# A change to a kernel

A Trainium2 kernel in Tile. Each change is traced through the code before it is run; then its result is given, and at the end why.

## The inputs

From the reference program:

~~~python
D_MODEL = 1024
BATCH = 1
SEQ = 1024
DEPTH = 1
D_MIX = D_MODEL
HEAD_DIM = 64
ATTN_WIDTH = D_MIX // 2
CONV_WIDTH = D_MIX - ATTN_WIDTH
N_HEADS = ATTN_WIDTH // HEAD_DIM
N_KV_HEADS = 2
GQA_GROUP = N_HEADS // N_KV_HEADS
KV_WIDTH = N_KV_HEADS * HEAD_DIM
N_CONV_GROUPS = CONV_WIDTH // HEAD_DIM
WINDOW = 128
CONV_K = 3
IN_WIDTH = ATTN_WIDTH + 2 * KV_WIDTH + 3 * CONV_WIDTH
N_KEYS = 128
N_EXPERTS = N_KEYS * N_KEYS
PEER_HEADS = 8
PEER_TOPK = 16
D_KEY = 256
D_HALF = D_KEY // 2
PEER_CHUNK = 128
EPS = 1e-6
NEG = -1e30
kernel_name = "hybrid_swa_sink_shortconv_peer_adaln"
_drawn_inputs = setup_inputs
def setup_inputs(seed: int = 0) -> dict:
    key = jax.random.key(seed)
    ks = jax.random.split(key, 20)
    D = D_MODEL
    f32 = jnp.float32
    return {
        "x": jax.random.normal(ks[0], (BATCH, SEQ, D), f32),
        "c": jax.random.normal(ks[1], (BATCH, D), f32),
        "w_ada": jax.random.normal(ks[2], (D, 6 * D), f32) * D ** -0.5,
        "b_ada": jax.random.normal(ks[3], (6 * D,), f32) * 0.02,
        "norm1_g": 1.0 + 0.02 * jax.random.normal(ks[4], (D,), f32),
        "w_in": jax.random.normal(ks[5], (D, IN_WIDTH), f32) * D ** -0.5,
        "b_in": jax.random.normal(ks[6], (IN_WIDTH,), f32) * 0.02,
        "attn_sinks": jax.random.normal(ks[7], (N_HEADS,), f32) * 0.5,
        "conv_w": jax.random.normal(ks[8], (CONV_K, CONV_WIDTH), f32) * CONV_K ** -0.5,
        "attn_out_g": 1.0 + 0.02 * jax.random.normal(ks[9], (ATTN_WIDTH,), f32),
        "conv_out_g": 1.0 + 0.02 * jax.random.normal(ks[10], (CONV_WIDTH,), f32),
        "w_out": jax.random.normal(ks[11], (D_MIX, D), f32) * D_MIX ** -0.5,
        "b_out": jax.random.normal(ks[12], (D,), f32) * 0.02,
        "norm2_g": 1.0 + 0.02 * jax.random.normal(ks[13], (D,), f32),
        "w_query": jax.random.normal(ks[14], (D, PEER_HEADS * D_KEY), f32) * D ** -0.5,
        "peer_keys1": jax.random.normal(ks[15], (PEER_HEADS, N_KEYS, D_HALF), f32) * D_HALF ** -0.5,
        "peer_keys2": jax.random.normal(ks[16], (PEER_HEADS, N_KEYS, D_HALF), f32) * D_HALF ** -0.5,
        "peer_u": jax.random.normal(ks[17], (N_EXPERTS, D), f32) * D ** -0.5,
        "peer_v": jax.random.normal(ks[18], (N_EXPERTS, D), f32) * PEER_HEADS ** -0.5,
        "final_g": 1.0 + 0.02 * jax.random.normal(ks[19], (D,), f32),
    }
def setup_inputs(seed=0):
    import zlib
    import numpy as np
    out = dict(_drawn_inputs(seed))
    spreads = {}
    factors = {'norm1_g': 2.99,
     'b_in': 2.671,
     'attn_sinks': 173.701,
     'attn_out_g': 14.636,
     'conv_out_g': 14.258,
     'b_out': 10.459,
     'norm2_g': 10.682,
     'final_g': 21.519}
    for name, (base, spread) in spreads.items():
        noise = np.random.default_rng([zlib.crc32(name.encode()), seed]).standard_normal(out[name].shape)
        drawn = base * np.exp(spread * noise) if base else spread * noise
        out[name] = __import__('jax').numpy.asarray(drawn.astype(out[name].dtype))
    for name, factor in factors.items():
        out[name] = (out[name] * factor).astype(out[name].dtype)
    return out
~~~

## The kernel

This version passes the check below. Parts that the changes do not touch are left out, as marked.

~~~python
from contextlib import ExitStack
from itertools import chain
import concourse.bass as bass
import concourse.tile as tile
from concourse import mybir
from concourse.masks import make_identity
from concourse._compat import with_exitstack
F32 = mybir.dt.float32
F32R = mybir.dt.float32r
BF16 = mybir.dt.bfloat16
I32 = mybir.dt.int32
U32 = mybir.dt.uint32
AF = mybir.ActivationFunctionType
ALU = mybir.AluOpType
PSUM = bass.MemoryType.PSUM
P = 128
T = 1024
D = 1024
NT = T // P
NC = D // P
NK = 128
EPS = 1e-6
NEG = -1e30
LOW = -3.0e38
SPARSE = [2, 6, 7]
DENSE = [0, 1, 3, 4, 5]
DENSE_CH = [(0, 3), (3, 2)]
GROUPS = [[0, 1, 2], [3, 4, 5], [6, 7]]
ND = len(DENSE)
WD = ND * P
TG = 32
NTG = WD // TG
CB = 4
SPREAD = 0.96
ROWS = (3, 7)
VRAW = 3
RATE_F = {("p", 1): 0.3, ("q", 1): 0.0, ("p", 2): 0.1, ("q", 2): 0.0}
RATE_G = {("p", 1): 0.65, ("q", 1): 0.0, ("p", 2): 1.25, ("q", 2): 0.4}
PACED = {mybir.EngineType.DVE, mybir.EngineType.Pool}
ORDERED = {mybir.EngineType.PE, mybir.EngineType.DVE, mybir.EngineType.Activation, mybir.EngineType.Pool, mybir.EngineType.SP}
V_BADA = 0
V_BIN = 48
V_N1 = 66
V_N2 = 74
V_MG = 82
V_CW = 90
V_C = 102
V_BO = 110
V_NCOL = 118
B_K = 4
class Beside:
    def __init__(self, gen):
        self.gen, self.due, self.done = gen, 0.0, 0
    def run(self, cost, rate):
        self.due += cost * rate
        while self.due >= 1.0 and self.gen is not None:
            self.due -= 1.0
            self.done += 1
            if next(self.gen, None) is None:
                self.gen = None
    def rest(self):
        while self.gen is not None:
            self.run(1.0, 1.0)
@with_exitstack
def block_kernel(
    ctx: ExitStack,
    tc: tile.TileContext,
    x: bass.AP,
    vecs: bass.AP,
    w_ada: bass.AP,
    b_ada: bass.AP,
    w_in: bass.AP,
    sinks: bass.AP,
    w_out: bass.AP,
    norm2_g: bass.AP,
# ... lines 76 to 82 left out
):
    nc = tc.nc
    cst = ctx.enter_context(tc.tile_pool(name="cst", bufs=1))
    dr = ctx.enter_context(tc.tile_pool(name="dr", bufs=1, space=bass.MemoryType.DRAM))
    ident = cst.tile([P, P], F32, name="ident")
    make_identity(nc, ident)
    eps = cst.tile([P, 1], F32, name="eps")
    nc.vector.memset(eps, EPS)
    vec = cst.tile([P, V_NCOL], F32, name="vec")
    nc.sync.dma_start(vec, vecs)
    sink = cst.tile([P, 8], F32, name="sink")
    nc.sync.dma_start(sink, sinks.partition_broadcast(P))
    sc = cst.tile([P, NC], F32, name="sc")
    nc.scalar.activation(sc, vec[:, V_C : V_C + NC], AF.Silu)
    acol = cst.tile([P, 48], F32, name="acol")
    A1 = cst.tile([P, NC], F32, name="A1")
    A2 = cst.tile([P, NC], F32, name="A2")
    gb = cst.tile([P, NC], F32, name="gb")
    zc = cst.tile([P, 4, 2], F32, name="zc")
    nc.vector.memset(zc, 0.0)
    hDH = cst.tile([P, NC, WD], F32R, name="hDH")
    hDL = cst.tile([P, NC, WD], F32R, name="hDL")
    x1_d = [dr.tile([P, D], F32, name=f"x1d{i}") for i in range(NT)]
    h2_d = {i: dr.tile([P, D], F32, name=f"h2d{i}") for i in SPARSE}
    a2_d = dr.tile([1, D], F32, name="a2_d")
    g2_d = dr.tile([1, D], F32, name="g2_d")
    s2_d = dr.tile([1, D], F32, name="s2_d")
    G_d = dr.tile([NTG, P, NK * TG], F32, name="G_d")
    idx = {}
    gates = {}
    def rms_rstd(srcs, dst, junk, name):
        n = len(srcs)
        ss = cst.tile([P, n], F32, tag="ss", name=f"ss_{name}", bufs=2)
        for i, s in enumerate(srcs):
            nc.scalar.activation(junk, s, AF.Square, accum_out=ss[:, i : i + 1])
        rt = cst.tile([P, n], F32, tag="rt", name=f"rt_{name}", bufs=2)
        nc.scalar.activation(rt, ss, AF.Sqrt, scale=1.0 / D, bias=eps)
        nc.vector.reciprocal(dst, rt)
    def top16(vals, v, ix):
        nc.vector.max(v[:, 0:8], vals)
        nc.vector.max_index(ix[:, 0:8], v[:, 0:8], vals)
        nc.vector.match_replace(vals, v[:, 0:8], vals, LOW)
        nc.vector.max(v[:, 8:16], vals)
        nc.vector.max_index(ix[:, 8:16], v[:, 8:16], vals)
    gp = ctx.enter_context(tc.tile_pool(name="gp", bufs=ROWS[0]))
    gs = ctx.enter_context(tc.tile_pool(name="gs", bufs=1))
    slx = ExitStack()
    with ExitStack() as fctx:
        sl_ = slx.enter_context(tc.tile_pool(name="sl", bufs=1, side="right"))
        fs = fctx.enter_context(tc.tile_pool(name="fs", bufs=1))
        pctx = ExitStack()
        ps_a = pctx.enter_context(tc.tile_pool(name="ps_a", bufs=4, space=PSUM, reuse_waits="tile"))
        ps_t = pctx.enter_context(tc.tile_pool(name="ps_t", bufs=4, space=PSUM, reuse_waits="tile"))
        def bank(which, name):
            return (ps_a if which == "a" else ps_t).tile([P, 512], F32, tag="b", name=name)
        NS = 1 + max(len(g) for g in GROUPS)
        kT = fs.tile([P, NS * P], F32, name="kT")
        vt = fs.tile([P, NS, P], F32, name="vt")
        mask = fs.tile([P, 2 * P], F32, name="mask")
# ... lines 142 to 148 left out
        sel = fs.tile([P, 7, 14], F32, name="sel")
# ... lines 150 to 153 left out
        selT = fs.tile([14, 7, P], F32, name="selT")
        for i in range(7):
            pt = bank("t", f"selT_ps{i}")
            nc.tensor.transpose(pt[:14, :P], sel[:, i, :], ident)
            nc.vector.tensor_copy(selT[:, i, :], pt[:14, :P])
        iota4 = sl_.tile([P, NK, 4], BF16, name="iota4")
        nc.gpsimd.iota(
            iota4, pattern=[[1, NK], [0, 4]], base=0, channel_multiplier=0, allow_small_or_imprecise_dtypes=True
        )
        class Weights:
            def __init__(self):
                self.src = [(w_in, k) for k in range(18)] + [(w_out, k) for k in range(NC)]
                self.src += [(w_query, k) for k in range(16)]
                self.src *= len(GROUPS)
                self.at, self.ready = 0, []
            def load(self):
# ... lines 170 to 174 left out
                raw = fs.tile([P, NC, P], F32, tag="wraw", name=f"raw_{name}", bufs=2)
                nc.sync.dma_start(raw.rearrange("p c j -> p (c j)"), dram[k])
                for q in range(2):
                    src = raw[:, q * (NC // 2) : (q + 1) * (NC // 2), :]
                    H = fs.tile([P, NC // 2, P], F32R, tag="wH", name=f"H_{name}_{q}", bufs=4)
                    L = fs.tile([P, NC // 2, P], F32R, tag="wL", name=f"L_{name}_{q}", bufs=4)
                    nc.scalar.copy(H, src)
                    nc.gpsimd.tensor_tensor(L, src, H.bitcast(F32), op=ALU.subtract)
                    self.ready.append((H, L))
            def take(self):
                if not self.ready:
                    self.load()
                hl = [self.ready.pop(0), self.ready.pop(0)]
                self.load()
                return hl
        weights = Weights()
        def fp_small(name):
            return cst.tile([P, 48], F32, tag="hc", name=name)
        class Front:
            def __init__(self, tiles, chunks, hH, hL, key):
                self.tiles, self.hH, self.hL, self.fp, self.key = tiles, hH, hL, None, key
                self.n = len(tiles)
                self.W = self.n * P
                self.chunks = [(a * P, n * P, a, n) for a, n in chunks]
                self.weights = weights
                self.cost = sum(24 * (w / 2350.0 + 0.014) for _, w, _, _ in self.chunks)
            def tmp(self, name):
                return self.fp.tile([P, self.W + 2], F32, tag="t", name=name, bufs=5)
            def sq(self, name):
                return self.fp.tile([P, 512], F32, tag="s", name=name, bufs=4)
            def big(self, name):
                return self.fp.tile([P, 8 * self.W], F32, tag="big", name=name, bufs=2)
            def lin(self, name):
                parts = self.weights.take()
                res = []
                for o, w, a, n in self.chunks:
                    ps = bank("a", f"lin_{self.key}{name}_{a}")
                    k = 0
                    for q, (H, L) in enumerate(parts):
                        for wt, h in ((H, self.hH), (H, self.hL), (L, self.hH)):
                            for c in range(NC // 2):
# ... lines 216 to 219 left out
                                k += 1
                    res.append((slice(o, o + w), ps[:, :w], a, n))
                return res
            def put(self, c, hf, o=0, beside=False):
                sl = slice(o, o + hf.shape[1])
                if c % 2 or beside:
                    nc.scalar.copy(self.hH[:, c, sl], hf)
                else:
                    nc.vector.tensor_copy(self.hH[:, c, sl], hf)
                sub = nc.gpsimd if beside else nc.vector
                sub.tensor_tensor(self.hL[:, c, sl], hf, self.hH[:, c, sl].bitcast(F32), op=ALU.subtract)
# ... lines 231 to 247 left out
            def rows_norm(self, dst, xb, rstd):
                for i in range(self.n):
                    if i % 2:
                        nc.vector.tensor_scalar(dst[:, i, :], xb[:, i, :], rstd[:, i : i + 1], None, op0=ALU.mult)
                    else:
                        nc.scalar.activation(dst[:, i, :], xb[:, i, :], AF.Copy, scale=rstd[:, i : i + 1])
            def first_norm(self, by=None, xb=None, hT=None):
                xb = (by or self).load_x(f"xa{self.key}", self, xb)
                yield
                rstd1 = cst.tile([P, self.n], F32, tag=f"rstd1_{self.n}", name=f"rstd1_{self.key}", bufs=2)
# ... lines 258 to 270 left out
            def put_all(self):
                for c in range(NC):
                    self.put(c, self.hT[:, c, :], 0, True)
            def load_x(self, name, of=None, xb=None):
                of = of or self
                if xb is None:
                    xb = self.big(f"{name}{self.key}")[:, : 8 * of.W].rearrange("p (a d) -> p a d", d=D)
                for j, i in enumerate(of.tiles):
                    nc.sync.dma_start(xb[:, j, :], x[i * P : (i + 1) * P, :])
                return xb
            def att_scores(self, j, qo):
# ... lines 282 to 286 left out
                def small(tag):
                    return cst.tile([P, 8], F32, tag=tag, name=f"{tag}{i}", bufs=2)
                mx = small("mx")
                S = []
# ... lines 291 to 336 left out
            def att_out(self, j, qo, S):
# ... lines 338 to 340 left out
                for kv in range(2):
                    for half in halves:
# ... lines 343 to 350 left out
                        pT = self.fp.tile([P, 512], F32, tag="pT", name=f"pTs{i}_{kv}{half}", bufs=2)
# ... lines 352 to 360 left out
            def head_norm(self, mixr, m0, m1):
# ... lines 362 to 386 left out
                hr = self.fp.tile([16, W], F32, tag="hr", name=f"hr{key}{m0}")
# ... lines 388 to 395 left out
            def run(self, prev=0, extra=None, modulate1=None, after=None):
# ... lines 397 to 484 left out
                ss8 = cst.tile([P, n, NC], F32, tag="ss8", name=f"ss8_{key}")
                for m in range(NC):
# ... lines 487 to 489 left out
                    for sl, ps, a, nn in res:
# ... lines 491 to 502 left out
                        for i in range(n):
                            junk = gs.tile([P, P], BF16, tag="junk", name=f"junk2{key}_{m}_{i}")
# ... lines 505 to 508 left out
                rstd2 = cst.tile([P, n], F32, tag="rstd2", name=f"rstd2_{key}")
                ss2 = cst.tile([P, n], F32, tag="ss2", name=f"ss2_{key}")
# ... lines 511 to 531 left out
                for hs in range(16):
                    for _ in range(0 if hs < 2 or hs == 15 else 2 if hs >= 9 else 1):
                        next(pre, None)
                    ky = fs.tile([P, P], F32, tag="key", name=f"key{key}_{hs}", bufs=2)
                    nc.sync.dma_start(ky, keysT[hs])
                    qq = self.tmp(f"qqs{key}_{hs}")
                    S = self.tmp(f"Sk{key}_{hs}")
# ... lines 539 to 556 left out
                    for j, i in enumerate(self.tiles):
                        if hs == 0:
                            tb[i] = sl_.tile([P, 2, 16, 8], BF16, tag="tb", name=f"tb{i}", bufs=ND)
                        if s == 0:
                            tvs[j] = sl_.tile([P, 2, 16], F32, tag=f"tv{j}", name=f"tv{i}_{h}", bufs=2)
                        ti = sl_.tile([P, 16], U32, tag="ti", name=f"ti{i}_{hs}", bufs=4)
# ... lines 563 to 568 left out
        def pairs_head(i, h, tv):
            if h == 0:
                scv[i] = sl_.tile([P, 8, 16], F32, tag="scv", name=f"scv{i}", bufs=ND)
                ci[i] = sl_.tile([P, 8, 16], U32, tag="ci", name=f"ci{i}", bufs=ND)
            cand = sl_.tile([P, 80], F32, tag="cand", name=f"cand{i}_{h}", bufs=2)
# ... lines 574 to 583 left out
        def select(i):
            sc_ = scv[i]
            if i in SPARSE:
                gt = cst.tile([P, P], F32, tag="gates", name=f"gates{i}", bufs=len(SPARSE))
            else:
                gt = sl_.tile([P, P], F32, tag="gatesd", name=f"gates{i}")
# ... lines 590 to 592 left out
            gsu = sl_.tile([P, 8], F32, tag="gs", name=f"gs{i}")
# ... lines 594 to 599 left out
            cu = sl_.tile([P, P], U32, tag="cu", name=f"cu{i}")
            nc.vector.tensor_copy(cu.rearrange("p (k h) -> p k h", h=8), ci[i].rearrange("p h k -> p k h"))
            t0 = sl_.tile([P, P], U32, tag="t0", name=f"t0_{i}")
            nc.vector.tensor_scalar(t0, cu, 56.0, None, op0=ALU.add)
            nc.vector.tensor_scalar(t0, t0, 3, None, op0=ALU.logical_shift_right)
            fa = sl_.tile([P, P], F32, tag="fa", name=f"fa{i}")
            nc.vector.tensor_scalar(fa, t0, 8.0, 0.0, op0=ALU.subtract, op1=ALU.max)
            t1 = sl_.tile([P, P], F32, tag="t1", name=f"t1_{i}")
            nc.vector.tensor_scalar(t1, cu, 72.0, 0.0, op0=ALU.subtract, op1=ALU.max)
            ca = sl_.tile([P, P], BF16, tag="ca", name=f"ca{i}")
# ... lines 610 to 614 left out
            cb = sl_.tile([P, P], BF16, tag="cb", name=f"cb{i}")
# ... lines 616 to 618 left out
            for s, cc in ((0, ca), (1, cb)):
                e = sl_.tile([P, P], F32, tag=f"e{s}", name=f"e{i}{s}")
                for q in range(2):
                    sl = slice(64 * q, 64 * q + 64)
                    eq = sl_.tile([P, 16, 64], BF16, tag="eq", name=f"eq{i}{s}{q}")
# ... lines 624 to 639 left out
        def ada_acc(fp, n):
            acc = fp.tile([P, 512], F32, tag="adaacc", name=f"adaacc{n}", bufs=2)
            for q in range(4):
                w = fp.tile([P, D], F32, tag="wada", name=f"wada{n}_{q}", bufs=6).rearrange("p (k f) -> p k f", k=2)
# ... lines 644 to 653 left out
        def ada_col(n, acc):
            pt = bank("t", f"ada_c{n}")
            for j in range(4):
                nc.tensor.matmul(pt[:, j : j + 1], acc[:, j * P : (j + 1) * P], ones[:, 0:1], start=True, stop=True)
            nc.vector.tensor_add(
                acol[:, 4 * n : 4 * n + 4], pt[:, 0:4], vec[:, V_BADA + 4 * n : V_BADA + 4 * n + 4]
            )
        def ada_row(fp, n, acc, dst):
            pb = bank("t", f"ada_b{n}")
            nc.tensor.matmul(pb, ones, acc, start=True, stop=True)
            nc.sync.dma_start(dst, b_ada[n * 512 : n * 512 + 512].partition_broadcast(P))
            nc.vector.tensor_add(dst, dst, pb)
        def modulate1(fp, at_two):
            for n in range(4):
                ada_col(n, ada_acc(fp, n))
                if n == 1:
                    at_two()
            nc.vector.scalar_tensor_tensor(
                A1, acol[:, 8:16], 1.0, vec[:, V_N1 : V_N1 + NC], op0=ALU.add, op1=ALU.mult
            )
        def ada_rest(fp, n):
# ... lines 675 to 678 left out
            if n == 5:
                nc.vector.tensor_mul(gb, acol[:, 16:24], vec[:, V_BO : V_BO + NC])
            elif n in (6, 7):
                r = fp.tile([P, 512], F32, tag="adar", name=f"adar{n}", bufs=2)
                ada_row(fp, n, acc, r)
                nc.sync.dma_start(s2_d[:, hs], r[0:1, :])
            elif n in (8, 9):
                r = fp.tile([P, 512], F32, tag="adar", name=f"adar{n}", bufs=2)
                ada_row(fp, n, acc, r)
                n2 = fp.tile([P, 512], F32, tag="adaacc", name=f"n2_{n}", bufs=2)
                nc.sync.dma_start(n2, norm2_g[hs].partition_broadcast(P))
                nc.vector.scalar_tensor_tensor(r, r, 1.0, n2, op0=ALU.add, op1=ALU.mult)
                nc.sync.dma_start(a2_d[:, hs], r[0:1, :])
                if n == 9:
                    nc.vector.scalar_tensor_tensor(
                        A2, acol[:, 32:40], 1.0, vec[:, V_N2 : V_N2 + NC], op0=ALU.add, op1=ALU.mult
                    )
            elif n >= 10:
                r = fp.tile([P, 512], F32, tag="adar", name=f"adar{n}", bufs=2)
                ada_row(fp, n, acc, r)
                nc.sync.dma_start(g2_d[:, hs], r[0:1, :])
        def dense_gates(gg, tiles):
            for i in tiles:
                yield from dense_gates1(gg, i)
        def dense_gates1(gg, i):
            e1, e2 = yield from select(i)
            pt = bank("t", f"eT{i}")
            for k, s in enumerate((e1, e2, gates[i])):
                nc.tensor.transpose(pt[:, k * P : (k + 1) * P], s, ident)
            eT = gg.tile([P, 2, P], BF16, tag="eT", name=f"eT{i}", bufs=1)
            gT = gg.tile([P, P], F32, tag="gT", name=f"gT{i}", bufs=1)
            nc.scalar.copy(eT.rearrange("p a b -> p (a b)"), pt[:, : 2 * P])
            nc.scalar.copy(gT, pt[:, 2 * P : 3 * P])
            tg0 = DENSE.index(i) * (P // TG)
            pend = []
            for tg in range(P // TG):
                stg = gg.tile([P, NK, TG], F32, tag="stg", name=f"stg{i}_{tg}", bufs=2)
                for q in range(TG // 4):
                    t0 = tg * TG + q * 4
                    oh2 = gg.tile([P, 4, NK], F32, tag="oh2", name=f"oh2_{i}_{t0}", bufs=3)
                    nc.vector.tensor_tensor(
                        oh2,
                        iota4.rearrange("p e t -> p t e"),
                        eT[:, 1, t0 : t0 + 4].unsqueeze(2).to_broadcast([P, 4, NK]),
                        op=ALU.is_equal,
                    )
                    oh1 = gg.tile([P, NK, 4], BF16, tag="oh1", name=f"oh1_{i}_{t0}", bufs=2)
                    nc.vector.tensor_tensor(
                        oh1, iota4, eT[:, 0, t0 : t0 + 4].unsqueeze(1).to_broadcast([P, NK, 4]), op=ALU.is_equal
                    )
                    og = gg.tile([P, 4, NK], F32, tag="og", name=f"og_{i}_{t0}", bufs=3)
                    if q % 3 == 2:
                        for k in range(4):
                            nc.scalar.activation(
                                og[:, k, :], oh1[:, :, k], AF.Copy, scale=gT[:, t0 + k : t0 + k + 1]
                            )
                    else:
                        nc.gpsimd.tensor_tensor(
                            og,
                            oh1.rearrange("p e t -> p t e"),
                            gT[:, t0 : t0 + 4].unsqueeze(2).to_broadcast([P, 4, NK]),
                            op=ALU.mult,
                        )
                    if pend:
                        pend.pop()()
                    def matmuls(oh2=oh2, og=og, stg=stg, tg=tg, q=q):
                        ps = bank("t", f"G{i}_{tg}_{q}")
                        for k in range(4):
                            nc.tensor.matmul(
                                ps[:, k * NK : (k + 1) * NK], oh2[:, k, :], og[:, k, :], start=True, stop=True
                            )
                        nc.scalar.copy(
                            stg[:, :, q * 4 : q * 4 + 4].rearrange("p e t -> p t e"),
                            ps.rearrange("p (t e) -> p t e", t=4),
                        )
                        if q == TG // 4 - 1:
                            nc.sync.dma_start(G_d[tg0 + tg], stg.rearrange("p e t -> p (e t)"))
                    pend.append(matmuls)
                    yield 1.2
            pend.pop()()
        rows_in = [gp] * ROWS[0]
        made = []
        def row(name):
            pool = rows_in[len(made) % len(rows_in)]
            made.append(name)
            return pool.tile([P, D], F32, tag="row", name=name, bufs=rows_in.count(pool))
        def finish(i, acc):
            def load(name, src):
                t = row(f"{name}{i}")
                nc.sync.dma_start(t, src)
                return t
            g2 = load("g2", g2_d[0].partition_broadcast(P))
            yield
            yield
# ... lines 773 to 778 left out
            nc.vector.tensor_tensor(acc, acc, xr, op=ALU.add)
            fg = load("fg", final_g.partition_broadcast(P))
            yield
            ss = cst.tile([P, 1], F32, tag="ssf", name=f"ssf{i}", bufs=2)
            nc.scalar.activation(xr, acc, AF.Square, accum_out=ss)
            nc.scalar.activation(ss, ss, AF.Sqrt, scale=1.0 / D, bias=eps)
            yield
            yield
            r = cst.tile([P, 1], F32, tag="rf", name=f"rf{i}", bufs=2)
            nc.vector.reciprocal(r, ss)
            nc.vector.scalar_tensor_tensor(xr, acc, r, fg, op0=ALU.mult, op1=ALU.mult)
            yield
            nc.sync.dma_start(out[i * P : (i + 1) * P, :], xr)
        def choose(i):
            e1, e2 = yield from select(i)
            ix = cst.tile([P, P], I32, tag="idx", name=f"idx{i}", bufs=len(SPARSE))
            nc.vector.scalar_tensor_tensor(ix, e1, 128.0, e2, op0=ALU.mult, op1=ALU.add)
            idx[i] = ix
        def sparse_experts():
            CH = 8
# ... lines 799 to 801 left out
            for i in SPARSE:
# ... lines 803 to 808 left out
                for c in range(nch):
                    last = order.index((i, "u", c * CH + CH - 1))
                    at.setdefault(last + (2 if c else 0), []).append(("gelu", i, c))
                    at.setdefault(last + (5 if c else 0), []).append(("gate", i, c))
                at.setdefault(last + 1, []).append(("fetch", after.get(i), 0))
                at.setdefault(last + 5, []).append(("h2", after.get(i), 0))
            rows, hs, h2, acc, av, wv = [], {}, {}, {}, {}, {}
            fin = []
            def do(what, i, c):
                sl = slice(c * CH, c * CH + CH)
                if what == "gelu":
                    nc.scalar.activation(wv[i][:, sl], av[i][:, sl], AF.Gelu)
                elif what == "gate":
                    nc.vector.tensor_tensor(wv[i][:, sl], wv[i][:, sl], gates[i][:, sl], op=ALU.mult)
                elif i in SPARSE and what == "fetch":
                    hs[i] = row(f"hs{i}")
                    nc.sync.dma_start(hs[i], h2_d[i])
                elif i in SPARSE and what == "h2":
                    h2[i] = ps_g.tile([P, D], F32, tag="h2", name=f"h2_{i}")
                    nc.scalar.copy(h2[i], hs[i])
            def gather(n):
                if n < len(order):
                    i, which, j = order[n]
                    t = row(f"{which}{i}_{j}")
                    nc.gpsimd.indirect_dma_start(
                        out=t,
                        out_offset=None,
                        in_=peer_u if which == "u" else peer_v,
                        in_offset=bass.IndirectOffsetOnAxis(ap=idx[i][:, j : j + 1], axis=0),
                    )
                    rows.append(t)
            yield from choose(SPARSE[0])
            do("fetch", SPARSE[0], 0)
            do("h2", SPARSE[0], 0)
            sent = 0
            for n, (i, which, j) in enumerate(order):
# ... lines 845 to 848 left out
                if which == "u":
                    if j == 0:
                        av[i] = gs.tile([P, P], F32, tag="av", name=f"av{i}", bufs=2)
                        wv[i] = gs.tile([P, P], F32, tag="wv", name=f"wv{i}", bufs=2)
# ... lines 853 to 855 left out
                elif j == 0:
                    acc[i] = ps_g.tile([P, D], F32, tag="acc", name=f"acc{i}")
                    nc.vector.tensor_scalar(acc[i], t, wv[i][:, 0:1], None, op0=ALU.mult)
                else:
                    nc.vector.scalar_tensor_tensor(
                        acc[i], t, wv[i][:, j : j + 1], acc[i], op0=ALU.mult, op1=ALU.add
                    )
                for what in at.get(n, ()):
                    do(*what)
                if which == "v" and j == P - 1:
                    fin.append(finish(i, acc[i]))
                elif fin and next(fin[0], 1) == 1:
                    fin.pop(0)
                yield 1.0
            for _ in fin[0]:
                yield 1.0
        def front(q, hH, hL):
            return Front(GROUPS[q], [(0, len(GROUPS[q]))], hH, hL, f"g{q}")
# ... lines 874 to 877 left out
        def norm_ahead(fr, by, xb, hT):
            yield from fr.first_norm(by, xb, hT)
            if xb is None:
                fr.put_all()
        with tc.tile_pool(name="f0", bufs=1) as f0:
            rest = [lambda n=n: ada_rest(f0, n) for n in range(4, 12)]
            fronts[0].fp = f0
            ones = f0.tile([P, P], F32, name="ones")
            nc.vector.memset(ones, 1.0)
            hT = f0.tile([P, NC, P], F32, name="hT0")
# ... lines 888 to 894 left out
        ps_g = ctx.enter_context(tc.tile_pool(name="ps_g", bufs=1, space=PSUM, reuse_waits="tile"))
        pctx = ExitStack()
        ps_a = pctx.enter_context(tc.tile_pool(name="ps_a2", bufs=2, space=PSUM, reuse_waits="tile"))
        ps_t = pctx.enter_context(tc.tile_pool(name="ps_t2", bufs=2, space=PSUM, reuse_waits="tile"))
        gg = fctx.enter_context(tc.tile_pool(name="gg", bufs=1, reuse_waits="tile", side="right"))
# ... lines 900 to 902 left out
        def ahead_of_last():
            gates_of.rest()
            st = gg.tile([P, NK, TG], F32, tag="stg", name="stg_x", bufs=2).rearrange("p a b -> p (a b)")
            xb = st[:, 0 : 2 * D].rearrange("p (a d) -> p a d", d=D)
            return norm_ahead(last, fronts[1], xb, st[:, 2 * D : 4 * D].rearrange("p (c t) -> p c t", c=NC))
        with tc.tile_pool(name="f1", bufs=1, reuse_waits="tile") as f1:
# ... lines 909 to 913 left out
        with tc.tile_pool(name="f2", bufs=1, reuse_waits="tile") as f2:
            last.hH = f2.tile([P, NC, 2 * P], F32R, name="hSH")
            last.hL = f2.tile([P, NC, 2 * P], F32R, name="hSL")
# ... lines 917 to 924 left out
    dp = ctx.enter_context(tc.tile_pool(name="dp", bufs=1, reuse_waits="tile"))
    ps_d = ctx.enter_context(tc.tile_pool(name="ps_d", bufs=2, space=PSUM, reuse_waits="tile"))
    ps_v = ctx.enter_context(tc.tile_pool(name="ps_v", bufs=2, space=PSUM, reuse_waits="tile"))
    rows_in += [dp] * (ROWS[1] - ROWS[0])
    accs = []
    def dense_experts():
# ... lines 931 to 933 left out
        Wp = {}
        Vp = {}
        Gt = {}
        def load_G(k, q):
            if q == 0:
                Gt[k] = dp.tile([P, NTG, CB * TG], F32, tag="G", name=f"Gb{k}", bufs=2)
            n = NTG // CB
            nc.sync.dma_start(
                Gt[k][:, q * n : (q + 1) * n, :],
                G_d.rearrange("g p f -> p g f")[:, q * n : (q + 1) * n, k * CB * TG : (k + 1) * CB * TG],
            )
        def fetch_U(b):
            raw = dp.tile([P, NC, P], F32, tag="U", name=f"U{b}", bufs=2)
            nc.sync.dma_start(raw.rearrange("p c j -> p (c j)"), peer_uT[b])
            Ur[b] = raw
        def split_U(b, part):
            if part == 0:
                H = dp.tile([P, NC, P], F32R, tag="UH", name=f"UH{b}", bufs=2)
                nc.scalar.copy(H, Ur[b])
                Up[b] = [H]
            else:
                L = dp.tile([P, NC, P], F32R, tag="UL", name=f"UL{b}", bufs=2)
                nc.gpsimd.tensor_tensor(L, Ur.pop(b), Up[b][0].bitcast(F32), op=ALU.subtract)
                Up[b].append(L)
        def fetch_V(b, hf):
            raw = dp.tile([P, 512], F32, tag="V", name=f"V{b}_{hf}", bufs=VRAW)
            nc.sync.dma_start(raw, peer_v[b * P : (b + 1) * P, hf * 512 : hf * 512 + 512])
            Vr[b, hf] = raw
        def split_V(v, part):
            b, hf = v
            if part == 0:
                H = dp.tile([P, 512], F32R, tag="VH", name=f"VH{b}_{hf}", bufs=2 * CB)
                nc.scalar.copy(H, Vr[v])
                Vp[v] = [H]
            else:
                L = dp.tile([P, 512], F32R, tag="VL", name=f"VL{b}_{hf}", bufs=2 * CB)
                nc.gpsimd.tensor_tensor(L, Vr.pop(v), Vp[v][0].bitcast(F32), op=ALU.subtract)
                Vp[v].append(L)
        def A(b):
            UH, UL = Up.pop(b)
            w = dp.tile([P, WD], F32, tag="W", name=f"W{b}", bufs=2)
            for a, n in DENSE_CH:
                sl = slice(a * P, (a + n) * P)
                ps = ps_d.tile([P, 512], F32, tag="a", name=f"A{b}_{a}")
                k = 0
                for u, h in ((UH, hDH), (UH, hDL), (UL, hDH)):
                    for c in range(NC):
                        nc.tensor.matmul(
                            ps[:, : n * P], u[:, c, :], h[:, c, sl], start=(k == 0), stop=(k == 3 * NC - 1)
                        )
                        k += 1
                nc.scalar.activation(w[:, sl], ps[:, : n * P], AF.Gelu)
                yield n * 24 * (P / 2350.0 + 0.005)
            def weigh():
                g = Gt[b // CB][:, :, (b % CB) * TG : (b % CB + 1) * TG]
                w3 = w.rearrange("p (g t) -> p g t", t=TG)
                nc.vector.tensor_tensor(w3, w3, g, op=ALU.mult)
            def high():
                H = dp.tile([P, WD], F32R, tag="WH", name=f"WH{b}", bufs=CB + 1)
                nc.scalar.copy(H, w)
                Wp[b] = [H]
            def low():
                L = dp.tile([P, WD], F32R, tag="WL", name=f"WL{b}", bufs=CB + 1)
                nc.vector.tensor_tensor(L, w, Wp[b][0].bitcast(F32), op=ALU.subtract)
                Wp[b].append(L)
            posts.extend([weigh, high, low])
        def V(k, hf, t):
            hs = slice(hf * 512, hf * 512 + 512)
            ts_ = slice(t * P, (t + 1) * P)
            ps = ps_v.tile([P, 512], F32, tag="v", name=f"V{k}_{hf}_{t}")
            n = 0
            for b in range(k * CB, (k + 1) * CB):
                WH, WL = Wp[b]
                VH, VL = Vp[b, hf]
                for w, v in ((WH, VH), (WH, VL), (WL, VH)):
                    nc.tensor.matmul(ps, w[:, ts_], v, start=(n == 0), stop=(n == 3 * CB - 1))
                    n += 1
            def post():
                if k == 0:
                    nc.vector.tensor_copy(accs[0][:, t, hs], ps)
                else:
                    nc.vector.tensor_tensor(accs[0][:, t, hs], accs[0][:, t, hs], ps, op=ALU.add)
                if k + 1 == nk:
                    end_half(t, hf)
            posts.append(post)
        nk = NK // CB
        seq = [("A", b) for b in range(CB)]
        for k in range(nk):
            if k + 1 < nk:
                seq.append(("A", (k + 1) * CB))
            if k + 1 < nk:
                seq += [("V", k, hf, t) for hf in range(2) for t in range(ND)]
            else:
                seq += [("V", k, hf, t) for t in range(ND) for hf in range(2)]
            if k + 1 < nk:
                seq += [("A", b) for b in range((k + 1) * CB + 1, (k + 2) * CB)]
        todo = [(b, hf) for hf in range(2) for b in range(CB)]
        ahead = iter([(b, hf) for k in range(nk) for hf in range(2) for b in range(k * CB, (k + 1) * CB)])
        posts, fins, shared = [], [], []
        def load_ends():
            gather.rest()
            for name, src in (("g2", g2_d[0]), ("fg", final_g)):
                r = dp.tile([P, NC, P], F32, tag="U", name=name, bufs=2).rearrange("p c j -> p (c j)")
                nc.sync.dma_start(r, src.partition_broadcast(P))
                shared.append(r)
            for i in DENSE:
                xr = row(f"xr{i}")
                nc.sync.dma_start(xr, x1_d[i])
                ss = cst.tile([P, 2], F32, tag="sse", name=f"sse{i}", bufs=2)
                shared.append((xr, ss))
        def end_half(t, hf):
            hs = slice(hf * 512, hf * 512 + 512)
            a = accs[0][:, t, hs]
            xr, ss = shared[2 + t]
            nc.vector.tensor_tensor(a, a, shared[0][:, hs], op=ALU.mult)
            nc.vector.tensor_tensor(a, a, xr[:, hs], op=ALU.add)
            nc.scalar.activation(xr[:, hs], a, AF.Square, accum_out=ss[:, hf : hf + 1])
        def end_tile(t):
            i = DENSE[t]
            xr, ss = shared[2 + t]
            nc.vector.tensor_tensor(ss[:, 0:1], ss[:, 0:1], ss[:, 1:2], op=ALU.add)
            nc.scalar.activation(ss[:, 0:1], ss[:, 0:1], AF.Sqrt, scale=1.0 / D, bias=eps)
            yield
            nc.vector.reciprocal(ss[:, 1:2], ss[:, 0:1])
            for hs in (slice(0, 512), slice(512, 1024)):
                nc.vector.scalar_tensor_tensor(
                    xr[:, hs], accs[0][:, t, hs], ss[:, 1:2], shared[1][:, hs], op0=ALU.mult, op1=ALU.mult
                )
                nc.sync.dma_start(out[i * P : (i + 1) * P, hs], xr[:, hs])
        def fetch_next():
            v = next(ahead, None)
            if v is not None:
                fetch_V(*v)
        fetch_U(0)
        fetch_U(1)
        for q in range(CB):
            load_G(0, q)
        for _ in range(VRAW):
            fetch_next()
        split_U(0, 0)
        split_U(0, 1)
        for u in seq:
            isA = u[0] == "A"
            vs = [todo.pop(0) for _ in range(min(2 if isA else 1, len(todo)))]
            old = posts[:]
            posts.clear()
            if isA:
                b = u[1]
                if old:
                    old.pop(0)()
                if b + 1 < NK:
                    split_U(b + 1, 0)
                for v in vs:
                    split_V(v, 0)
                if b // CB + 1 < nk:
                    load_G(b // CB + 1, b % CB)
                if old:
                    old.pop(0)()
                for q, cost in enumerate(A(b)):
                    if q == 0:
                        if b + 1 < NK:
                            split_U(b + 1, 1)
                        if b + 2 < NK:
                            fetch_U(b + 2)
                        if old:
                            old.pop(0)()
                    else:
                        for v in vs:
                            split_V(v, 1)
                            fetch_next()
                    yield cost
            else:
                _, k, hf, t = u
                if k + 1 == nk and hf == t == 0:
                    load_ends()
                last = (k + 1) * CB - 1
                if last not in Wp:
                    while old:
# ... lines 1112 to 1115 left out
                for p in old[:2]:
                    p()
                yield 1.3
                for p in old[2:]:
                    p()
                for v in vs:
                    split_V(v, 1)
                    fetch_next()
                for f in fins[:]:
                    if next(f, 1) == 1:
                        fins.remove(f)
                if k + 1 == nk and hf == 0 and t > 0:
                    fins.append(end_tile(t - 1))
                if t == ND - 1 and k + 1 < nk:
                    todo += [(b, hf) for b in range((k + 1) * CB, (k + 2) * CB)]
                yield 1.3
        while posts:
            posts.pop(0)()
        fins.append(end_tile(ND - 1))
        for f in fins:
            for _ in f:
                pass
    left = len(SPARSE) * 256 + 14 - gather.done
    total = NK * (7.3 + 2.6 * 2 * ND / CB) * SPREAD
    with tc.manual_schedule(engines=ORDERED):
        for n, cost in enumerate(dense_experts()):
            for _ in range(0 if n < 1 or n > 8 else 2 if n < 8 else 9):
                next(chosen, None)
            if n == 8:
                slx.close()
                ap = ctx.enter_context(tc.tile_pool(name="ap", bufs=1, reuse_waits="tile", side="right"))
                accs.append(ap.tile([P, ND, D], F32, name="acc_d"))
# ... lines 1148 to 1150 left out
def _layout(inp):
    import numpy as np
    a = {k: np.asarray(v) for k, v in inp.items()}
    def cols(v):
        return v.reshape(-1, P).T
# ... lines 1156 to 1158 left out
    for cb in range(4):
        for base in (1280, 1792, 768):
            order.append(base + P * cb + np.arange(P))
    inp_ = np.concatenate(order)
    def blocks(w):
        return w.reshape(NC, P, -1, P).transpose(2, 1, 0, 3).reshape(-1, P, NC * P)
    mg = np.concatenate([a["attn_out_g"], a["conv_out_g"]])[mixp]
    cw = a["conv_w"].reshape(3, 4, P).transpose(2, 1, 0).reshape(P, 12)
    vecs = np.concatenate(
        [
            cols(a["b_ada"]),
# ... lines 1170 to 1180 left out
    return {
        "x": a["x"][0],
        "vecs": vecs,
        "w_ada": a["w_ada"].reshape(NC, P, 12, 512).transpose(2, 1, 0, 3),
        "b_ada": a["b_ada"],
        "w_in": blocks(a["w_in"][:, inp_]),
        "sinks": a["attn_sinks"],
        "w_out": blocks(a["w_out"][mixp]),
        "norm2_g": a["norm2_g"],
        "w_query": blocks(a["w_query"]),
        "keysT": keys.reshape(16, P, P).transpose(0, 2, 1),
        "peer_u": a["peer_u"],
        "peer_uT": a["peer_u"].reshape(NK, P, NC, P).transpose(0, 3, 2, 1).reshape(NK, P, NC * P),
        "peer_v": a["peer_v"],
        "final_g": a["final_g"],
    }
def kernel(**inputs):
# ... lines 1198 to 1203 left out
    for name, v in _layout(inputs).items():
        v = np.ascontiguousarray(v)
        arrays[f"in_{name}_dram"] = v
        args.append(
            nc.dram_tensor(f"in_{name}_dram", v.shape, mybir.dt.from_np(v.dtype), kind="ExternalInput").ap()
        )
    args.append(nc.dram_tensor("out_0_dram", (T, D), F32, kind="ExternalOutput").ap())
# ... lines 1211 to 1215 left out
~~~

## The check

Each version is built for the chip and then run in the instruction-level simulator with its race detector on. The run must end, and the outputs must be finite and agree with the reference within bounds. A version can fail by a data race, a semaphore race, a deadlock, NaN or inf, wrong values, a read of memory that it has not written, or a refusal by the build. The simulator fills memory that was never written with NaN and refuses most reads of bytes that still belong to an earlier tile. Tile gives a tile its slot at its first write; tiles of one tag take their slots in the order in which the code first writes them, while other ready work may be reordered; a deadlock over slots is found when the kernel is built.

## Change 1, to the kernel above

~~~diff
--- before.py
+++ after.py
@@ -31,6 +31,7 @@
 TG = 32
 NTG = WD // TG
 CB = 4
+GB = 2
 SPREAD = 0.96
 ROWS = (3, 7)
 VRAW = 3
@@ -84,16 +85,8 @@
     nc = tc.nc
     cst = ctx.enter_context(tc.tile_pool(name="cst", bufs=1))
     dr = ctx.enter_context(tc.tile_pool(name="dr", bufs=1, space=bass.MemoryType.DRAM))
-    ident = cst.tile([P, P], F32, name="ident")
-    make_identity(nc, ident)
     eps = cst.tile([P, 1], F32, name="eps")
     nc.vector.memset(eps, EPS)
-    vec = cst.tile([P, V_NCOL], F32, name="vec")
-    nc.sync.dma_start(vec, vecs)
-    sink = cst.tile([P, 8], F32, name="sink")
-    nc.sync.dma_start(sink, sinks.partition_broadcast(P))
-    sc = cst.tile([P, NC], F32, name="sc")
-    nc.scalar.activation(sc, vec[:, V_C : V_C + NC], AF.Silu)
     acol = cst.tile([P, 48], F32, name="acol")
     A1 = cst.tile([P, NC], F32, name="A1")
     A2 = cst.tile([P, NC], F32, name="A2")
@@ -107,7 +100,7 @@
     a2_d = dr.tile([1, D], F32, name="a2_d")
     g2_d = dr.tile([1, D], F32, name="g2_d")
     s2_d = dr.tile([1, D], F32, name="s2_d")
-    G_d = dr.tile([NTG, P, NK * TG], F32, name="G_d")
+    G_d = dr.tile([NK // GB, P, NTG, GB * TG], F32, name="G_d")
     idx = {}
     gates = {}
     def rms_rstd(srcs, dst, junk, name):
@@ -130,6 +123,14 @@
     with ExitStack() as fctx:
         sl_ = slx.enter_context(tc.tile_pool(name="sl", bufs=1, side="right"))
         fs = fctx.enter_context(tc.tile_pool(name="fs", bufs=1))
+        ident = fs.tile([P, P], F32, name="ident")
+        make_identity(nc, ident)
+        vec = fs.tile([P, V_NCOL], F32, name="vec")
+        nc.sync.dma_start(vec, vecs)
+        sink = fs.tile([P, 8], F32, name="sink")
+        nc.sync.dma_start(sink, sinks.partition_broadcast(P))
+        sc = fs.tile([P, NC], F32, name="sc")
+        nc.scalar.activation(sc, vec[:, V_C : V_C + NC], AF.Silu)
         pctx = ExitStack()
         ps_a = pctx.enter_context(tc.tile_pool(name="ps_a", bufs=4, space=PSUM, reuse_waits="tile"))
         ps_t = pctx.enter_context(tc.tile_pool(name="ps_t", bufs=4, space=PSUM, reuse_waits="tile"))
@@ -752,7 +753,10 @@
                             ps.rearrange("p (t e) -> p t e", t=4),
                         )
                         if q == TG // 4 - 1:
-                            nc.sync.dma_start(G_d[tg0 + tg], stg.rearrange("p e t -> p (e t)"))
+                            nc.scalar.dma_start(
+                                G_d.rearrange("b p g f -> p g b f")[:, tg0 + tg],
+                                stg.rearrange("p (b e) t -> p b (e t)", e=GB),
+                            )
                     pend.append(matmuls)
                     yield 1.2
             pend.pop()()
@@ -934,14 +938,10 @@
         Wp = {}
         Vp = {}
         Gt = {}
-        def load_G(k, q):
-            if q == 0:
-                Gt[k] = dp.tile([P, NTG, CB * TG], F32, tag="G", name=f"Gb{k}", bufs=2)
-            n = NTG // CB
-            nc.sync.dma_start(
-                Gt[k][:, q * n : (q + 1) * n, :],
-                G_d.rearrange("g p f -> p g f")[:, q * n : (q + 1) * n, k * CB * TG : (k + 1) * CB * TG],
-            )
+        def load_G(j):
+            if j < NK // GB:
+                Gt[j] = dp.tile([P, NTG, GB * TG], F32, tag="G", name=f"Gb{j}", bufs=2)
+                nc.sync.dma_start(Gt[j], G_d[j])
         def fetch_U(b):
             raw = dp.tile([P, NC, P], F32, tag="U", name=f"U{b}", bufs=2)
             nc.sync.dma_start(raw.rearrange("p c j -> p (c j)"), peer_uT[b])
@@ -952,7 +952,7 @@
                 nc.scalar.copy(H, Ur[b])
                 Up[b] = [H]
             else:
-                L = dp.tile([P, NC, P], F32R, tag="UL", name=f"UL{b}", bufs=2)
+                L = dp.tile([P, NC, P], F32R, tag="UL", name=f"UL{b}")
                 nc.gpsimd.tensor_tensor(L, Ur.pop(b), Up[b][0].bitcast(F32), op=ALU.subtract)
                 Up[b].append(L)
         def fetch_V(b, hf):
@@ -985,15 +985,17 @@
                 nc.scalar.activation(w[:, sl], ps[:, : n * P], AF.Gelu)
                 yield n * 24 * (P / 2350.0 + 0.005)
             def weigh():
-                g = Gt[b // CB][:, :, (b % CB) * TG : (b % CB + 1) * TG]
+                g = Gt[b // GB][:, :, (b % GB) * TG : (b % GB + 1) * TG]
                 w3 = w.rearrange("p (g t) -> p g t", t=TG)
                 nc.vector.tensor_tensor(w3, w3, g, op=ALU.mult)
+                if b % GB == GB - 1:
+                    load_G(b // GB + 2)
             def high():
-                H = dp.tile([P, WD], F32R, tag="WH", name=f"WH{b}", bufs=CB + 1)
+                H = dp.tile([P, WD], F32R, tag="WH", name=f"WH{b}", bufs=2 * CB)
                 nc.scalar.copy(H, w)
                 Wp[b] = [H]
             def low():
-                L = dp.tile([P, WD], F32R, tag="WL", name=f"WL{b}", bufs=CB + 1)
+                L = dp.tile([P, WD], F32R, tag="WL", name=f"WL{b}", bufs=2 * CB)
                 nc.vector.tensor_tensor(L, w, Wp[b][0].bitcast(F32), op=ALU.subtract)
                 Wp[b].append(L)
             posts.extend([weigh, high, low])
@@ -1019,14 +1021,11 @@
         nk = NK // CB
         seq = [("A", b) for b in range(CB)]
         for k in range(nk):
-            if k + 1 < nk:
-                seq.append(("A", (k + 1) * CB))
-            if k + 1 < nk:
-                seq += [("V", k, hf, t) for hf in range(2) for t in range(ND)]
-            else:
-                seq += [("V", k, hf, t) for t in range(ND) for hf in range(2)]
-            if k + 1 < nk:
-                seq += [("A", b) for b in range((k + 1) * CB + 1, (k + 2) * CB)]
+            vu = [("V", k, hf, t) for hf in range(2) for t in range(ND)]
+            for q in range(CB):
+                if k + 1 < nk:
+                    seq.append(("A", (k + 1) * CB + q))
+                seq += vu[q * 2 * ND // CB : (q + 1) * 2 * ND // CB]
         todo = [(b, hf) for hf in range(2) for b in range(CB)]
         ahead = iter([(b, hf) for k in range(nk) for hf in range(2) for b in range(k * CB, (k + 1) * CB)])
         posts, fins, shared = [], [], []
@@ -1066,13 +1065,13 @@
                 fetch_V(*v)
         fetch_U(0)
         fetch_U(1)
-        for q in range(CB):
-            load_G(0, q)
+        for j in range(2):
+            load_G(j)
         for _ in range(VRAW):
             fetch_next()
         split_U(0, 0)
         split_U(0, 1)
-        for u in seq:
+        for n, u in enumerate(seq):
             isA = u[0] == "A"
             vs = [todo.pop(0) for _ in range(min(2 if isA else 1, len(todo)))]
             old = posts[:]
@@ -1085,19 +1084,17 @@
                     split_U(b + 1, 0)
                 for v in vs:
                     split_V(v, 0)
-                if b // CB + 1 < nk:
-                    load_G(b // CB + 1, b % CB)
                 if old:
                     old.pop(0)()
                 for q, cost in enumerate(A(b)):
                     if q == 0:
-                        if b + 1 < NK:
-                            split_U(b + 1, 1)
                         if b + 2 < NK:
                             fetch_U(b + 2)
                         if old:
                             old.pop(0)()
                     else:
+                        if seq[n + 1][0] == "A":
+                            split_U(b + 1, 1)
                         for v in vs:
                             split_V(v, 1)
                             fetch_next()
@@ -1116,6 +1113,10 @@
                 for p in old[:2]:
                     p()
                 yield 1.3
+                if seq[n - 1][0] == "A":
+                    b = seq[n - 1][1] + 1
+                    if b < NK:
+                        split_U(b, 1)
                 for p in old[2:]:
                     p()
                 for v in vs:
@@ -1124,7 +1125,7 @@
                 for f in fins[:]:
                     if next(f, 1) == 1:
                         fins.remove(f)
-                if k + 1 == nk and hf == 0 and t > 0:
+                if k + 1 == nk and hf == 1 and t > 0:
                     fins.append(end_tile(t - 1))
                 if t == ND - 1 and k + 1 < nk:
                     todo += [(b, hf) for b in range((k + 1) * CB, (k + 2) * CB)]
~~~

### Trace

1. The diff, in order.
   - Adds `GB = 2`.
   - Moves `ident`, `vec`, `sink`, `sc` from `cst` to `fs`.
   - Reshapes `G_d` to [64, 128, 20, 64].
   - Moves the G store from the SP queue to the Activation queue, with new patterns.
   - `load_G(j)` loads one [P, 20, 64] tile, tag `G`, 2 slots.
   - Tag `UL` drops from 2 slots to the pool default of 1.
   - `weigh` indexes by `GB` and issues `load_G(b // GB + 2)` on odd b.
   - Tags `WH` and `WL` go from 5 slots to 8.
   - `seq` spreads the A units between V units, and the last k becomes hf-major.
   - `enumerate(seq)` is used, and the low part of U is split later.
   - `end_tile(t - 1)` is queued at `hf == 1`.

2. Moved constants: who reads them after `fs` closes? Printed readers of `ident` (selT, `dense_gates1`) and `vec` (the moved `sc` activation, `ada_col`, `modulate1`, `ada_rest`) sit inside `fctx`, and writes precede reads. The final phase reads `eps`, which stays in `cst`. `select`, run through `chosen` after `fctx`, is partly left out; its printed lines name none of the four.

3. Space in the dense phase.
   - `G`: 2*10240 becomes 2*5120, -10240 bytes.
   - `UL`: -4096 bytes.
   - `WH` and `WL`: 3*2560 each, +15360 bytes.
   - `dp` therefore grows by 1024 bytes.
   - `cst` loses 512 + 472 + 32 + 32 = 1048 bytes, before any padding.

   The net is -24 bytes, and in the front phase the four tiles only change pool. No new space demand results.

4. G layout. The store target `"b p g f -> p g b f"` at `[:, tg0 + tg]` is [128, 64, 64], and the source `"p (b e) t -> p b (e t)"` with e = 2 is [128, 64, 64], so f = e*32 + t. For b = 5, `weigh` reads Gt[2], columns 32 to 63: e = 1 of pair 2, row 5. This matches. The Trainium skill's page on DMA allows a plain copy from ACT (HWDGE). The partition is dim 0 on the SBUF side. Runs are 256 B, 64 per partition, 512 per engine, far under its 65,535 limit. The legality suspicion is answered.

5. G slots. `load_G(0)` and `load_G(1)` fill both. `weigh(1)` reads Gt[0], then issues `load_G(2)` into that slot. `weigh(127)` asks for j = 65, which the `NK // GB` = 64 guard skips. Each reload follows its last reader in program order, so no cycle forms there.

6. `UL` with one slot: can `split_U(b + 1, 1)` come before A(b) has issued all its matmuls? In A0 to A3 the next unit is A, and the split runs at q = 1, after both chunks. For A(4) the next unit is V(0,0,0), which performs it after `yield 1.3`. The slices of `vu` are 0:2, 2:5, 5:7, 7:10, never empty, so every later A is followed by a V and the split precedes the next A. At A(127) the V unit computes b = 128 and skips. `fetch_U(b + 2)` takes raw slot b, whose low split was issued earlier. `seq[n + 1]` always exists since V units end the list. The order holds.

7. `WH`/`WL`, 8 slots: while V(k) reads 4k to 4k+3, blocks 4k+4 to 4k+7 are made. The `high` of 4k+8 runs after V(k,1,4). For k = 0, A(4) pops all three posts of A(3) before V(0,0,0). Enough slots.

8. `VH`/`VL`, 8 slots: hf 0 of the next k is queued after V(k,0,4). A(4k+6) takes two, V(k,1,0) and V(k,1,1) one each. hf 1 is queued after V(k,1,4) and taken by A(4k+8), V(k+1,0,0), V(k+1,0,1), before V(k+1,1,0). The part-0 split in a V unit is in lines left out. No reader comes too early on the printed schedule.

9. `n == 8` in the outer loop: A0 to A3 give yields 0 to 7 and A4 gives 8, still before V(0,0,0) posts into `accs[0]`. Unchanged.

10. The last k = 31. The units are now V(31,0,0..4), then V(31,1,0..4). Each post calls `end_half(t, hf)`, whose last line is `nc.scalar.activation(xr[:, hs], a, AF.Square, accum_out=ss[:, hf : hf + 1])`. Is each `ss` available for that time? `load_ends` makes five of them: `ss = cst.tile([P, 2], F32, tag="sse", name=f"sse{i}", bufs=2)`. No hunk touches that line, so there are two slots.

11. Slots of `sse` by hand.
    - V(31,0,1) runs `end_half(0,0)`: first write of ss for t = 0, slot 0.
    - V(31,0,2) runs `end_half(1,0)`: slot 1.
    - V(31,0,3) runs `end_half(2,0)`: first write of the third tile, so it needs slot 0 released.

    Later accessors of the first tile: `end_half(0,1)` writes its column 1, in V(31,1,1). `end_tile(0)` is queued at the end of V(31,1,1), advances in V(31,1,2) and finishes in V(31,1,3). All follow `end_half(2,0)` in the program.

12. Can the scheduler move them ahead? The section is inside `tc.manual_schedule(engines=ORDERED)`, and ORDERED includes Activation. The Square of `end_half(2,0)` waits for the release of slot 0. That release needs the Square of `end_half(0,1)` and the Sqrt of `end_tile(0)`, both behind it on Activation. This is a closed cycle. Even without that order, tiles t = 2, 3, 4 need slots while every earlier one awaits its hf 1 half.

13. Did the earlier order fit two slots? It ran t-major: `end_tile(0)` was queued in V(31,1,0) (hf 0, t 1 in the argument order k, hf, t), advanced in the next unit and finished in V(31,0,2). `end_half(2,0)` came one unit after that. At most two `ss` were live, so the count agrees with `bufs=2` and the reorder is what breaks it.

14. Rest of the tail: five `xr` rows fit the 7 row slots. `end_half(t-1,1)` runs in `old[:2]` before `end_tile(t-1)` is queued, so the values would be right if the schedule existed.

15. Weighing: the layout, `UL`, W, V and G changes hold on the printed lines. The cycle over tag `sse` is certain on every schedule, and it is met while the kernel is built, before any simulated instruction. The forecast is a deadlock over slots.

Verdict before the run: it deadlocks (chance of passing: 4 in 100).

### Result

The version deadlocked.

~~~text
DeadlockException: Deadlock detected!
Tile sse3_29587 (needed by I-29674, InstActivation from kernel.py::1049) is waiting for a slot of tag 'sse' of pool 'cst' (bufs=2); all of that tag's slots are held by sse0_29581, sse1_29584.
Tile V31_1_4_29771 (needed by I-29772, InstMatmult from kernel.py::1011) is waiting for a slot of tag 'v' of pool 'ps_v' (bufs=2); all of that tag's slots are held by V31_1_2_29728, V31_1_3_29747.
If the tiles on a line above must be live at the same time, raise bufs= for their tag or give some of them another tag.
  line 1212, in kernel: with _tile.TileContext(nc, schedule_with_timeline_sim=True) as tc:
~~~

## Trying a fix

Steps 10 to 12 found this: sse3, the third dense tile, needs a slot of `sse` while sse0 and sse1 hold both. The V31_1_4 line is the same stall backed up into `ps_v`. The repair must keep five statistics pairs live; one shared tile does so in nearly the old space.

~~~diff
--- before.py
+++ after.py
@@ -1036,9 +1036,9 @@
                 nc.sync.dma_start(r, src.partition_broadcast(P))
                 shared.append(r)
-            for i in DENSE:
+            sse = cst.tile([P, 2 * ND], F32, tag="sse", name="sse")
+            for t, i in enumerate(DENSE):
                 xr = row(f"xr{i}")
                 nc.sync.dma_start(xr, x1_d[i])
-                ss = cst.tile([P, 2], F32, tag="sse", name=f"sse{i}", bufs=2)
-                shared.append((xr, ss))
+                shared.append((xr, sse[:, 2 * t : 2 * t + 2]))
         def end_half(t, hf):
             hs = slice(hf * 512, hf * 512 + 512)
~~~

One `sse` tile has one first write and no later tile waits for its slot, so the cycle is gone. Each dense tile keeps its own two columns. The data take 40 bytes per partition against 16 before, an extra 24 that the change's net saving covers. Any added dependency between columns follows program order. The remaining risk is a hidden fault in the left-out V lines or in the new G store. Chance of passing: 85 in 100.

The patched version passed the check.

The run confirms that the slot cycle is gone; the patched version was not run on a chip. The patch cures the fault by keeping five column pairs apart in one tile, and keeps the hf-major last block. Its 24 extra bytes use up exactly the trace's net saving, before any padding. No hunk was tested alone, and the V lines left out stay unseen. No other place of this slip shows in print.

## Why change 1 failed

Where the order on an engine is fixed, a tag needs as many slots as it has tiles that are, at one time in that engine's order, between their first write and a later use on that same engine. Where the order is free, the scheduler may finish an earlier tile before the next first write. The new `vu` loop makes each dense tile's two halves five V units apart, while `ORDERED` fixes Activation's order. Before the change, the t-major last block ended `end_tile(0)` one unit before `end_half(2,0)`, so two slots sufficed.

On a chip. The build stops while the instructions are being ordered, so no program exists and nothing reaches a chip.

The trace in hindsight. The forecast was right. Steps 10 to 12 decided it.

Step 13 is false where it says "`end_tile(0)` was queued in V(31,1,0) (hf 0, t 1": in the order k, hf, t that unit is V(31,0,1); V(31,1,0) is hf 1, t 0. Its finish in V(31,0,2) is right.

Step 8 is false at the last trip: "taken by A(4k+8), V(k+1,0,0), V(k+1,0,1)". For k = 30 there is no A(128); V(31,0,0) to V(31,0,3) take one each, still before V(31,1,0).

Step 12's claim for no engine order was not run and does not follow from the code: the hf 1 Square of tile 0 does not read the result of the blocked Square, so a free scheduler could issue it and `end_tile(0)` first and release slot 0. Step 15's "certain on every schedule" is too wide for the same reason; the cycle is certain under the order that `ORDERED` fixes.

Steps 2 and 8 touch left-out lines. The patched version's pass settles the doubts about layout, `UL`, W and V slots for this check.

To carry over. When a loop over two halves and several tiles changes from tile-major to half-major, recount how many tiles of each tag stay live between their first and last half, and compare with `bufs`, also for tags whose lines the change leaves alone.
